# A change to a kernel

A Trainium2 kernel in Tile. Each change is traced through the code before it is run; then its result is given, and at the end why.

## The inputs

From the reference program:

~~~python
D_MODEL = 1024
BATCH = 1
SEQ = 1024
DEPTH = 1
CHUNK = 64
EPS = 1e-6
GLA_HEADS = 4
GLA_DK = 128
GLA_DV = 128
GLA_LOWRANK = 16
GLA_TAU = 16.0
GLA_QK = GLA_HEADS * GLA_DK
GLA_V = GLA_HEADS * GLA_DV
SGU_GROUPS = 4
SGU_GROUP_DIM = 128
SGU_BLOCK = 128
SGU_W = SGU_GROUPS * SGU_GROUP_DIM
PEER_HEADS = 8
PEER_DKEY = 256
PEER_NKEYS = 128
PEER_TOPK = 16
PEER_EXPERTS = PEER_NKEYS * PEER_NKEYS
PEER_TOKEN_BLOCK = 128
IN_COLS = (GLA_QK, GLA_QK, GLA_V, GLA_V, GLA_LOWRANK, SGU_W, SGU_W, D_MODEL, D_MODEL)
IN_WIDTH = sum(IN_COLS)
kernel_name = "hybrid_gla_sgu_peer_block"
_drawn_inputs = setup_inputs
def setup_inputs(seed: int = 0) -> dict:
    key = jax.random.key(seed)
    ks = jax.random.split(key, 24)
    f32 = jnp.float32
    L, D = DEPTH, D_MODEL
    nrm = lambda k, shape, scale: jax.random.normal(k, shape, f32) * scale
    return {
        "x": jax.random.normal(ks[0], (BATCH, SEQ, D), f32),
        "norm1_g": 1.0 + nrm(ks[1], (L, D), 0.02),
        "w_in": nrm(ks[2], (L, D, IN_WIDTH), D ** -0.5),
        "w_gate_up": nrm(ks[3], (L, GLA_LOWRANK, GLA_QK), GLA_LOWRANK ** -0.5),
        "b_gate": 1.0 + nrm(ks[4], (L, GLA_QK), 0.1),
        "gla_norm_g": 1.0 + nrm(ks[5], (L, GLA_V), 0.02),
        "sgu_ln_g": 1.0 + nrm(ks[6], (L, SGU_W), 0.02),
        "sgu_ln_b": nrm(ks[7], (L, SGU_W), 0.02),
        "sgu_w": nrm(ks[8], (L, SGU_GROUPS, SGU_BLOCK, SGU_BLOCK), 0.5 * SGU_BLOCK ** -0.5),
        "sgu_b": 1.0 + nrm(ks[9], (L, SGU_GROUPS, SGU_BLOCK), 0.02),
        "w_branch_a": nrm(ks[10], (L, GLA_V, D), GLA_V ** -0.5),
        "w_branch_b": nrm(ks[11], (L, SGU_W, D), SGU_W ** -0.5),
        "w_out": nrm(ks[12], (L, D, D), D ** -0.5),
        "norm2_g": 1.0 + nrm(ks[13], (L, D), 0.02),
        "peer_wq": nrm(ks[14], (L, D, PEER_HEADS * PEER_DKEY), D ** -0.5),
        "peer_k1": nrm(ks[15], (L, PEER_NKEYS, PEER_DKEY // 2), (PEER_DKEY // 2) ** -0.5),
        "peer_k2": nrm(ks[16], (L, PEER_NKEYS, PEER_DKEY // 2), (PEER_DKEY // 2) ** -0.5),
        "peer_u": nrm(ks[17], (L, PEER_EXPERTS, D), D ** -0.5),
        "peer_v": nrm(ks[18], (L, PEER_EXPERTS, D), PEER_HEADS ** -0.5),
        "final_g": 1.0 + nrm(ks[19], (D,), 0.02),
    }
def setup_inputs(seed=0):
    import zlib
    import numpy as np
    out = dict(_drawn_inputs(seed))
    spreads = {}
    factors = {'gla_norm_g': 64.664,
     'sgu_ln_g': 140.776,
     'sgu_ln_b': 138.804,
     'sgu_b': 65.345,
     'final_g': 22.737,
     'norm2_g': 20.09}
    for name, (base, spread) in spreads.items():
        noise = np.random.default_rng([zlib.crc32(name.encode()), seed]).standard_normal(out[name].shape)
        drawn = base * np.exp(spread * noise) if base else spread * noise
        out[name] = __import__('jax').numpy.asarray(drawn.astype(out[name].dtype))
    for name, factor in factors.items():
        out[name] = (out[name] * factor).astype(out[name].dtype)
    return out
~~~

## The kernel

This version passes the check below. Parts that the changes do not touch are left out, as marked.

~~~python
from contextlib import ExitStack
import concourse.bass as bass
import concourse.tile as tile
from concourse import mybir
from concourse.masks import make_identity
from concourse._compat import with_exitstack
F32 = mybir.dt.float32
F32R = mybir.dt.float32r
BF16 = mybir.dt.bfloat16
I32 = mybir.dt.int32
U32 = mybir.dt.uint32
AF = mybir.ActivationFunctionType
ALU = mybir.AluOpType
AX = mybir.AxisListType
SYNC = mybir.DependencyInfo(mybir.DependencyClass.Sync, mybir.DependencyReason.DATA)
NOSYNC = mybir.DependencyInfo(mybir.DependencyClass.NoSync, mybir.DependencyReason.DATA)
PSUM = bass.MemoryType.PSUM
DRAM = bass.MemoryType.DRAM
P = 128
T = 1024
D = 1024
DC = D // P
NBLK = T // P
EPS = 1e-6
HEADS = 8
TOPK = 16
HK = HEADS * TOPK
NEG = -3.0e38
GROUPS = ("gg", "ggd", "ddd")
HEAD = 72
GI = 4
GT = 32
G2 = 4
GVB = 6
RAWB = {"h": 3, "u": 2, "v": 2}
GUB = 5
GUX = 4
WZB = 2
ARB = 2
UAHEAD = (4, 2)
VAHEAD = 2
ROWV = (1, 3)
WRB = 2
TGB = 5
GAHEAD = 2
RATE_TOPK = 0.55
RATE_TOPK2 = 1.4
RATE_U = (0.35, 0.7, 0.65)
RATE_V = (0.2, 0.4, 0.3)
RATE_R = (0.25, 0.65)
RATE_G = 1.0
SCRATCH = 4096
RECTS = ((0, 1, 16), (1, 3, 8), (4, 4, 4), (8, 8, 1))
NCAND = sum(na * nb for _, na, nb in RECTS)
CH_SV, CH_K, CH_V, CH_R, CH_SU, CH_Q, CH_GA, CH_GB = 0, 4, 8, 12, 16, 20, 24, 32
@with_exitstack
def block_kernel(ctx: ExitStack, tc: tile.TileContext, a, out):
    nc = tc.nc
    kinds = "".join(GROUPS)
    DB = [b for b in range(NBLK) if kinds[b] == "d"]
    GB = [b for b in range(NBLK) if kinds[b] == "g"]
    ROWS = [GB[n] for n in ROWV]
    NB = len(DB)
    TB = NB * P
    const = ctx.enter_context(tc.tile_pool(name="const", bufs=1))
    keep = ctx.enter_context(tc.tile_pool(name="keep", bufs=1))
    dram = ctx.enter_context(tc.tile_pool(name="dram", bufs=1, space=DRAM))
    pmm = ctx.enter_context(tc.tile_pool(name="pmm", bufs=4, space=PSUM))
    gat = ctx.enter_context(tc.tile_pool(name="gat", bufs=1))
    fx0 = ctx.enter_context(ExitStack())
    pools = {"sm": fx0.enter_context(tc.tile_pool(name="psm", bufs=4, space=PSUM))}
    fr = fx0.enter_context(tc.tile_pool(name="fr", bufs=1))
    tkx = ctx.enter_context(ExitStack())
    kd = tkx.enter_context(tc.tile_pool(name="kd", bufs=1, side="right"))
    pools["gux"] = tkx.enter_context(tc.tile_pool(name="gux", bufs=1, side="right"))
    tk = tkx.enter_context(tc.tile_pool(name="tk", bufs=1, side="right"))
    ident = const.tile([P, P], F32, name="ident")
    make_identity(nc, ident)
    iota_f = const.tile([P, TOPK], BF16, name="iota_f")
    nc.gpsimd.iota(iota_f, pattern=[[1, TOPK]], base=0, channel_multiplier=0,
                   allow_small_or_imprecise_dtypes=True)
    h_d = [dram.tile([P, D], F32, name=f"h_d{b}") for b in range(NBLK)]
    n2_d = [dram.tile([P, D], F32, name=f"n2_d{b}") for b in range(NBLK)]
    s_d = [dram.tile([P, 2 * HEADS, P], F32, name=f"s_d{b}") for b in range(NBLK)]
    idx_f, ij, gate = {}, {}, {}
    for b in range(NBLK):
        if b in DB:
            ij[b] = kd.tile([P, 2, HK], F32, name=f"ij{b}")
        else:
            idx_f[b] = keep.tile([P, HK], F32, name=f"idx_f{b}")
        gate[b] = (kd if b in DB else keep).tile([P, HK], F32, name=f"gate{b}")
    g_d = {b: dram.tile([P // GT, P, P, GT], F32, name=f"g_d{b}") for b in DB}
    iota_r = const.tile([P, P], BF16, name="iota_r")
    nc.gpsimd.iota(iota_r, pattern=[[1, P]], base=0, channel_multiplier=0, allow_small_or_imprecise_dtypes=True)
    state0 = fr.tile([P, 4, P], F32, name="state", tag="state", bufs=2)
    nc.vector.memset(state0, 0.0)
    S = {"state": state0, "group": 0}
    last = {}
    def paced(ins):
        if "pe" in last:
            tc.add_manual_dep(ins.ins, last["pe"].name, SYNC, reason="pace")
        return ins.ins
    def queued(ins, engine):
        if engine in last:
            tc.add_manual_dep(ins.ins, last[engine].name, NOSYNC, reason="pace")
    def mm_ps(name):
        t = pmm.tile([P, 512], F32, name=name, tag="mm")
        return t
    def sm_ps(name):
        t = pools["sm"].tile([P, 512], F32, name=name, tag="sm")
        return t
    def rstd_of(pool, v, n, name):
        r = pool.tile([P, n], F32, name=name + "r", tag="nr", bufs=4)
        nc.vector.tensor_scalar(r.bitcast(I32), v.bitcast(I32), -0.5, float(0x5f3759df), op0=ALU.mult, op1=ALU.add)
        h = pool.tile([P, n], F32, name=name + "h", tag="nh", bufs=2)
        nc.vector.tensor_scalar(h, v, -0.5, None, op0=ALU.mult)
        q = pool.tile([P, n], F32, name=name + "q", tag="nq", bufs=2)
# ... lines 118 to 125 left out
    def var_tile(pool, n, name):
        return pool.tile([P, n], F32, name=name + "v", tag="nv", bufs=2)
    def square_half(pool, ss, x, half, junk):
        nc.scalar.activation(junk, x[:, half * 512:(half + 1) * 512], AF.Square, scale=D ** -0.5,
                             accum_out=ss[:, half:half + 1])
    def ss_tile(pool, name):
        return pool.tile([P, 2], F32, name=name + "ss", tag=name + "ss", bufs=4)
    def rstd_rows(pool, ss, name):
        v = var_tile(pool, 1, name)
        nc.vector.tensor_scalar(v, ss[:, 0:1], ss[:, 1:2], EPS, op0=ALU.add, op1=ALU.add)
        return rstd_of(pool, v, 1, name)
    def scale_rows(o, x, r, g):
        for half in range(2):
            hs = slice(half * 512, (half + 1) * 512)
            nc.vector.scalar_tensor_tensor(o[:, hs], x[:, hs], r, g[:, hs], op0=ALU.mult, op1=ALU.mult)
    def transpose_split(src, hi, lo, nch):
        for c0 in range(0, nch, 4):
            ps = sm_ps("tp")
            for c in range(4):
                nc.tensor.transpose(ps[:, c * P:(c + 1) * P], src[:, (c0 + c) * P:(c0 + c + 1) * P], ident)
            pv = ps.rearrange("p (c t) -> p c t", c=4)
            nc.scalar.activation(hi[:, c0:c0 + 4, :], pv, AF.Copy)
            nc.vector.tensor_tensor(lo[:, c0:c0 + 4, :], pv, hi[:, c0:c0 + 4, :].bitcast(F32), op=ALU.subtract)
    kT = const.tile([P, 2, P], F32, name="kT")
    wgb = fr.tile([17, 512], F32, name="wgb")
    wga = wgb
    mask = fr.tile([P, P], F32, name="mask")
# ... lines 153 to 156 left out
    ind = fr.tile([P, 2], F32, name="ind")
# ... lines 158 to 160 left out
    def bcast_row(pool, src, n, name, tag=None, bufs=1):
        t = pool.tile([P, n], F32, name=name, tag=tag or name, bufs=bufs)
        nc.sync.dma_start(t, src.to_broadcast([P, n]))
        return t
    wal = fr.tile([P, DC, 16], F32, name="wal")
    wsp = fr.tile([P, 4, P], F32, name="wsp")
    lnT = fr.tile([P, 2, 4], F32, name="lnT")
    sgb = fr.tile([P, 512], F32, name="sgb")
    gout = fr.tile([P, 512], F32, name="gout")
    def load_constants():
# ... lines 171 to 177 left out
        ones = fr.tile([P, P], F32, name="ones")
# ... lines 179 to 187 left out
    def front_all(groups, pump, after_group):
        TGM = max(len(g) for g in groups) * P
        fx = ExitStack()
        fp = fx.enter_context(tc.tile_pool(name="fp", bufs=1))
        wp = fx.enter_context(tc.tile_pool(name="wp", bufs=2))
        wk = fx.enter_context(tc.tile_pool(name="wk", bufs=2))
        def load_w(src, c0, n):
            hi = wp.tile([P, DC, n * P], F32R, name="whi", tag="whi")
            lo = wp.tile([P, DC, n * P], F32R, name="wlo", tag="wlo")
            for j in range(n):
                raw = wp.tile([P, DC, P], F32, name="wraw", tag="wraw", bufs=WRB)
                nc.sync.dma_start(raw, src[c0 + j])
                sl = slice(j * P, (j + 1) * P)
                nc.scalar.activation(hi[:, :, sl], raw, AF.Copy)
                eng = nc.gpsimd if S["group"] else nc.vector
                eng.tensor_tensor(lo[:, :, sl], raw, hi[:, :, sl].bitcast(F32), op=ALU.subtract)
            return hi, lo
        def mm3(ps, lh, ll, rh, rl, n, stop=True):
            for c in range(n):
                nc.tensor.matmul(ps, lh(c), rh(c), start=c == 0, stop=False)
                nc.tensor.matmul(ps, lh(c), rl(c), start=False, stop=False)
                mm = nc.tensor.matmul(ps, ll(c), rh(c), start=False, stop=stop and c == n - 1)
            last["pe"] = mm.ins
            pump(n * 3 * ps.shape[-1] / 2400.0)
        def pair(name, tag, n, TG):
            hi = fp.tile([P, n, TGM], F32R, name=name + "h", tag=tag + "h")
            lo = fp.tile([P, n, TGM], F32R, name=name + "l", tag=tag + "l")
            return hi[:, :, :TG], lo[:, :, :TG]
# ... lines 216 to 230 left out
        def proj_tr(G, src, c0, n, evac, m):
            mh, ml = m
            TG = G["TG"]
            for c2 in range(0, n, 2):
                hi, lo = load_w(src, c0 + c2, 2)
                for j in range(2):
                    sl = slice(j * P, (j + 1) * P)
                    ps = mm_ps("pt")
                    mm3(ps[:, :TG], lambda c: hi[:, c, sl], lambda c: lo[:, c, sl],
                        lambda c: mh[:, c, :], lambda c: ml[:, c, :], DC)
                    evac(c2 + j, ps[:, :TG])
        def per_block(G, name, tag):
            pairs = [fp.tile([P, 2, 512], F32, name=name, tag=f"{tag}{b}") for b in range(0, G["nb"], 2)]
            return [pairs[b // 2][:, b % 2, :] for b in range(G["nb"])]
        def sq():
            t = wk.tile([P, 512], BF16, name="sq", tag="sq", bufs=1)
            return t
        def norm1_load(G):
            G["kv"] = []
            xq = fp.tile([P, 1, D], F32, name="xq", tag="q")
            for b in range(G["nb"]):
                x = xq[:, b, :] if b < 1 else fp.tile([P, D], F32, name="xs", tag=f"s{2 * b - 2}")
                t0 = (G["g0"] + b) * P
                nc.sync.dma_start(x, a["x"][t0:t0 + P, :])
                G["kv"].append(x)
                if b == 0:
                    G["g1"] = bcast_row(fp, a["g1"], D, "g1", "grow")
        def norm1_rows(G, b):
            x = G["kv"][b]
            ss = ss_tile(wk, "r1")
            for half in range(2):
                square_half(wk, ss, x, half, sq())
            scale_rows(x, x, rstd_rows(wk, ss, "r1"), G["g1"])
        def norm1_tr(G):
            G["n1"] = pair("n1", "nA", DC, G["TG"])
            for b in range(G["nb"]):
                bl = slice(b * P, (b + 1) * P)
                transpose_split(G["kv"][b], G["n1"][0][:, :, bl], G["n1"][1][:, :, bl], DC)
        def sv_proj(G):
            G["sv"] = per_block(G, "sv", "s")
            proj_nat(G, a["wt"], CH_SV, lambda b, sl, ps: nc.scalar.activation(
                G["sv"][b][:, sl], ps, AF.Gelu_apprx_tanh), G["n1"])
        def sgu_block(G, b):
            sv, su, (ybh, ybl) = G["sv"][b], G["su"], G["yb"]
            st = wk.tile([P, 6], F32, name="st", tag="st")
            nc.vector.bn_stats(st, sv)
            mv = wk.tile([P, 2], F32, name="mv", tag="mv")
# ... lines 278 to 295 left out
        def decay_block(G, b):
            bl = slice(b * P, (b + 1) * P)
            zp = sm_ps("zp")
            nc.tensor.matmul(zp, G["alr"][:, bl], wga, start=True, stop=True)
            la = G["scr"][:, b, :]
            z = G["scr"][:, G["nb"] + b, :]
            nc.scalar.activation(z, zp, AF.Copy)
            nc.vector.scalar_tensor_tensor(la, z, -1.0, z, op0=ALU.mult, op1=ALU.min)
            return z, la
        def decay_ln(zl, la):
            nc.scalar.activation(la, la, AF.Exp)
            nc.scalar.activation(la, la, AF.Ln, bias=1.0)
            for z, l in zl:
                nc.vector.scalar_tensor_tensor(l, z, 0.0, l, op0=ALU.min, op1=ALU.subtract)
        def decay_rest(G, b, la):
            sp = sm_ps("sp")
            nc.tensor.matmul(sp, mask, la, start=True, stop=True)
            nc.scalar.activation(G["kd"][b], sp, AF.Exp, scale=1.0 / 16.0)
            tp = sm_ps("tot")
            for h in range(4):
                nc.tensor.matmul(tp[:, h * 2:h * 2 + 2], la[:, h * P:(h + 1) * P], ind, start=True, stop=True)
            dec = fp.tile([P, 8], F32, name="dec", tag=f"dec{b}")
            nc.scalar.activation(dec, tp[:, 0:8], AF.Exp, scale=1.0 / 16.0)
            G["dec"].append(dec)
        def state_block(G, b):
            kd, vv, dec = G["kd"][b], G["vv"][b], G["dec"][b]
            op = sm_ps("op")
            for ch in range(2):
# ... lines 324 to 328 left out
                new = fr.tile([P, 4, P], F32, name="state", tag="state", bufs=2)
# ... lines 330 to 338 left out
            ss = wk.tile([P, 4], F32, name="oss", tag="oss")
# ... lines 340 to 349 left out
        def branches(G):
            TG, nb, n1 = G["TG"], G["nb"], G["n1"]
            su = fp.tile([P, 4, TGM], F32, name="su", tag="q")
# ... lines 353 to 355 left out
            alr = fp.tile([17, TGM], F32, name="alr")
            nc.vector.memset(alr, 1.0)
            wah = wp.tile([P, DC, P], F32R, name="wah", tag="whi")
            wall = wp.tile([P, DC, P], F32R, name="wall", tag="wlo")
# ... lines 360 to 368 left out
            kvt = fp.tile([P, nb, D], F32, name="kv", tag="nBh")
            kv = [kvt[:, b, :] for b in range(nb)]
            G["scr"] = fp.tile([P, 2 * nb, 512], F32, name="scr", tag="nBl")
# ... lines 372 to 383 left out
            qT = fp.tile([P, 4, TGM], F32, name="qT", tag="q")
# ... lines 385 to 390 left out
            def r_evac(b, sl, ps):
                th = G["scr"][:, b, sl]
                nc.scalar.activation(th, ps, AF.Tanh, scale=0.5)
                rs = G["rs"][b][:, sl]
                nc.vector.scalar_tensor_tensor(rs, th, 1.0, ps, op0=ALU.add, op1=ALU.mult)
                nc.vector.tensor_tensor(rs, rs, gout[:, sl], op=ALU.mult)
# ... lines 397 to 402 left out
        def merge(G, nxt):
# ... lines 404 to 408 left out
            for c2 in range(0, DC, 2):
                tgs = {}
                for br, base in ((0, CH_GA), (1, CH_GB)):
                    def g_evac(j, ps):
                        tg = wk.tile([P, TGM], F32, name="tg", tag="tg", bufs=TGB)
                        nc.scalar.activation(tg[:, :TG], ps, AF.Tanh, scale=0.5)
                        tgs[br, j] = tg[:, :TG]
# ... lines 416 to 435 left out
            ht = [fp.tile([P, D], F32, name="ht", tag=("yah", "yal", "ybh", "ybl")[b]) for b in range(nb)]
# ... lines 437 to 442 left out
            def n2_tr(b):
                bl = slice(b * P, (b + 1) * P)
                transpose_split(ht[b], G["n2"][0][:, :, bl], G["n2"][1][:, :, bl], DC)
            for q2 in range(2):
                def o_evac(b, sl, ps):
                    hs = ht[b][:, q2 * 512 + sl.start:q2 * 512 + sl.stop]
                    nc.vector.scalar_tensor_tensor(hs, ps, 0.5, hs, op0=ALU.mult, op1=ALU.add)
                    if sl.start:
                        square_half(wk, ss[b], ht[b], q2, sq())
                    if q2 and sl.start:
                        nc.sync.dma_start(h_d[G["g0"] + b], ht[b])
                        scale_rows(ht[b], ht[b], rstd_rows(wk, ss[b], "r2"), g2)
                        nc.sync.dma_start(n2_d[G["g0"] + b], ht[b])
                        if not nxt and b:
                            n2_tr(b - 1)
# ... lines 458 to 463 left out
        def queries(G):
            TG, nb = G["TG"], G["nb"]
            late = []
            def scores():
                c, qp = late.pop(0)
                G["heads"] = (c + 1) // 2
                sps = sm_ps("sps")
                for b in range(nb):
                    nc.tensor.matmul(sps[:, b * P:(b + 1) * P], qp[:, b * P:(b + 1) * P], kT[:, c % 2, :],
                                     start=True, stop=True)
                sc = wk.tile([P, TGM], F32, name="sc", tag="tg", bufs=TGB)
                nc.scalar.activation(sc[:, :TG], sps[:, :TG], AF.Copy)
                for b in range(nb):
                    nc.sync.dma_start(s_d[G["g0"] + b][:, c, :], sc[:, b * P:(b + 1) * P])
            def q_evac(c, ps):
                qp = wk.tile([P, TGM], F32, name="qp", tag="tg", bufs=TGB)
                nc.scalar.activation(qp[:, :TG], ps, AF.Copy)
                if late:
                    scores()
                late.append((c, qp))
            proj_tr(G, a["wq"], 0, 2 * HEADS, q_evac, G["n2"])
            scores()
        Gs, g0 = [], 0
# ... lines 487 to 503 left out
    def top16(v, ix, s):
        n = s.shape[-1]
        nc.vector.max(v[:, 0:8], s)
        nc.vector.max_index(ix[:, 0:8], v[:, 0:8], s)
        s2 = tk.tile([P, P], F32, name="s2")
        nc.vector.match_replace(out=s2[:, :n], in_to_replace=v[:, 0:8], in_values=s, imm_value=NEG)
        nc.vector.max(v[:, 8:16], s2[:, :n])
        nc.vector.max_index(ix[:, 8:16], v[:, 8:16], s2[:, :n])
    def topk_steps(b, G):
        vals = tk.tile([P, HK], F32, name="vals")
        pos = tk.tile([P, HK], U32, name="pos")
        ix = tk.tile([P, 2, HK], U32, name="ix")
        xi = tk.tile([P, 2, HK], BF16, name="xi")
        ab = tk.tile([P, 2, HK], BF16, name="ab")
        yz = ij[b] if b in DB else tk.tile([P, 2, HK], F32, name="yz")
        sm = tk.tile([P, HEADS], F32, name="sm")
        rc = tk.tile([P, HEADS], F32, name="rc")
        v = tk.tile([P, HEADS, 2, TOPK], F32, name="v")
        cd = tk.tile([P, HEADS, NCAND], F32, name="cd")
        for h in range(HEADS):
# ... lines 524 to 526 left out
            s = tk.tile([P, 2, P], F32, name="s")
# ... lines 528 to 561 left out
        for h0 in range(0, HEADS, nh):
            hk = slice(h0 * TOPK, (h0 + nh) * TOPK)
            for half in range(2):
                eq = tk.tile([P, TOPK, nh * TOPK], BF16, name="eq", tag="cd")
                sh = [P, TOPK, nh * TOPK]
                nc.vector.tensor_tensor(eq, ab[:, half, hk].unsqueeze(1).to_broadcast(sh),
                                        iota_f.unsqueeze(2).to_broadcast(sh), op=ALU.is_equal)
                e4 = eq.rearrange("p j (h k) -> p j h k", h=nh)
                nc.vector.tensor_tensor(e4, e4, xi[:, half, hk].rearrange("p (h j) -> p j h", h=nh).unsqueeze(3)
                                        .to_broadcast([P, TOPK, nh, TOPK]), op=ALU.mult)
                nc.vector.tensor_reduce(yz[:, half, hk], eq.rearrange("p j k -> p k j"), axis=AX.X, op=ALU.add)
                yield 3.2
        if b in GB:
            nc.vector.scalar_tensor_tensor(idx_f[b], y, float(P), z, op0=ALU.mult, op1=ALU.add)
        g = gate[b].rearrange("p (h k) -> p h k", h=HEADS)
        vb = vals.rearrange("p (h k) -> p h k", h=HEADS)
        nc.vector.tensor_tensor(g, vb, vb[:, :, 0:1].to_broadcast([P, HEADS, TOPK]), op=ALU.subtract)
        nc.scalar.activation(gate[b], gate[b], AF.Exp)
        nc.vector.tensor_reduce(sm, g, axis=AX.X, op=ALU.add)
        nc.vector.reciprocal(rc, sm)
        nc.vector.tensor_tensor(g, g, rc.unsqueeze(2).to_broadcast([P, HEADS, TOPK]), op=ALU.mult)
        decoded.add(b)
        yield 1.5
    def gate_steps(gb, b):
        while b not in decoded:
            yield WAIT
        tp = sm_ps("gtp")
        for n, src in enumerate((ij[b][:, 0, :], ij[b][:, 1, :], gate[b])):
            queued(nc.tensor.transpose(tp[:, n * P:(n + 1) * P], src, ident), "pe")
        T = gb.tile([P, 3, P], F32, name="gT")
        queued(nc.scalar.activation(T[:, 0:3, :].rearrange("p n t -> p (n t)"), tp[:, 0:3 * P], AF.Copy), "act")
        yield 1.0
        st, late = [None], []
        def product():
            q, J, W = late.pop(0)
            ps = sm_ps("gp")
            for x in range(4):
                queued(nc.tensor.matmul(ps[:, x * P:(x + 1) * P], J[:, x, :], W[:, x, :], start=True, stop=True), "pe")
            t0 = 4 * q % GT
            if t0 == 0:
                st[0] = gb.tile([P, P, GT], F32, name="gst", bufs=3)
            queued(nc.scalar.activation(st[0][:, :, t0:t0 + 4], ps.rearrange("p (t i) -> p i t", t=4), AF.Copy), "act")
            if t0 + 4 == GT:
                nc.sync.dma_start(g_d[b][4 * q // GT], st[0])
        for q in range(P // 4):
            J = gb.tile([P, 4, P], F32, name="gJ", bufs=GAHEAD + 1)
            W = gb.tile([P, 4, P], F32, name="gW", bufs=GAHEAD + 1)
            qs = slice(4 * q, 4 * q + 4)
            queued(nc.vector.tensor_tensor(J, T[:, 1, qs].unsqueeze(2).to_broadcast([P, 4, P]),
                                           iota_r.unsqueeze(1).to_broadcast([P, 4, P]), op=ALU.is_equal), "dve")
            queued(nc.vector.tensor_tensor(W, T[:, 0, qs].unsqueeze(2).to_broadcast([P, 4, P]),
                                           iota_r.unsqueeze(1).to_broadcast([P, 4, P]), op=ALU.is_equal), "dve")
            for x in range(4):
                t = 4 * q + x
                queued(nc.scalar.activation(W[:, x, :], W[:, x, :], AF.Copy, scale=T[:, 2, t:t + 1]), "act")
            late.append((q, J, W))
            if len(late) > GAHEAD:
                product()
            yield 2.3
        while late:
            product()
        yield 0
    def finish(pool, b, x, fg, junk):
        ss = ss_tile(pool, "rf")
        for half in range(2):
            square_half(pool, ss, x, half, junk[:, half * 512:(half + 1) * 512])
        scale_rows(x, x, rstd_rows(pool, ss, "rf"), fg)
        nc.sync.dma_start(out[b * P:(b + 1) * P, :], x)
    ws, iTs, iis, wz, hvs, turn = {}, {}, {}, [], {}, [0]
    def start_v(gv):
        pools["gatv"] = gv
        for r in range(WZB):
            wz.append(gv.tile([P, 4, 64], F32, name=f"wz{r}"))
            nc.gpsimd.memset(wz[r], 0.0)
    def gv_tile():
        return pools["gatv"].tile([P, D], F32, name="gv", bufs=GVB)
    def gu_tile():
        turn[0] += 1
        if "gux" in pools and turn[0] % (GUB + GUX) < GUX:
            return pools["gux"].tile([P, D], F32, name="gux", bufs=GUX)
        return gat.tile([P, D], F32, name="gu", bufs=GUB)
    def final_g():
        return bcast_row(pools["gatv"], a["gf"], D, "fg", "gv", GVB)
    def gather_steps():
        def u_steps(b):
            while b not in decoded:
                yield WAIT
            ii = gat.tile([P, HK], I32, name="ii", bufs=2)
            nc.vector.tensor_copy(ii, idx_f[b])
            n2 = gat.tile([P, D], F32, name="gn2")
            nc.sync.dma_start(n2, n2_d[b])
            hv = hvs[b] = gat.tile([P, HK], F32, name="hv", bufs=4)
            us = []
            def dot():
                u, k = us.pop(0)
                queued(nc.vector.scalar_tensor_tensor(u, u, 1.0, n2, op0=ALU.mult, op1=ALU.mult,
                                                      accum_out=hv[:, k:k + 1]), "dve")
            def flush():
                while us:
                    dot()
            S["flush"] = flush
            iis[b] = ii
            for k in range(HK):
                u = gu_tile()
                paced(nc.gpsimd.indirect_dma_start(out=u, out_offset=None, in_=a["pu"],
                                                   in_offset=bass.IndirectOffsetOnAxis(ap=ii[:, k:k + 1], axis=0)))
                us.append((u, k))
                if len(us) > UAHEAD["gux" not in pools]:
                    dot()
                yield 1.4
            while us:
                dot()
            ws[b] = None
            yield 0
        def weights_of(b):
            gv = pools["gatv"]
            w = gv.tile([P, HK], F32, name="w", bufs=2)
            nc.scalar.activation(w, hvs[b], AF.Gelu_apprx_tanh)
            nc.vector.tensor_tensor(w, w, gate[b], op=ALU.mult)
            ws[b] = w
            if b in ROWS:
                return
            tp = mm_ps("wtp")
            queued(nc.tensor.transpose(tp[:, 0:P], idx_f[b], ident), "pe")
            iTs[b] = gv.tile([P, P], I32, name="iT", bufs=2)
            queued(nc.scalar.activation(iTs[b], tp[:, 0:P], AF.Copy), "act")
            tp = mm_ps("wtp")
            queued(nc.tensor.transpose(tp[:, 0:P], w, ident), "pe")
            wT = gv.tile([P, 32, 4], F32, name="wT", bufs=2)
            queued(nc.scalar.activation(wT.rearrange("p t g -> p g t"),
                                        tp[:, 0:P].rearrange("p (g t) -> p g t", g=4), AF.Copy), "act")
            ws[b] = wT
        def v_rows(b):
            weights_of(b)
            w = ws[b]
            res = gat.tile([P, D], F32, name="rh", tag="gu", bufs=GUB)
            nc.sync.dma_start(res, h_d[b])
            acc = pools["pr"].tile([P, 2, 512], F32, name="racc").rearrange("p a d -> p (a d)")
            vs, src = [], [res]
            def add():
                v, k = vs.pop(0)
                o = res_out() if k == HK - 1 else acc
                queued(nc.vector.scalar_tensor_tensor(o, v, w[:, k:k + 1], src[0], op0=ALU.mult, op1=ALU.add), "dve")
                src[0] = o
            def res_out():
                return gat.tile([P, D], F32, name="rres", tag="gu", bufs=GUB)
            for k in range(HK):
                v = gv_tile() if k % 2 else gat.tile([P, D], F32, name="gr", tag="gu", bufs=GUB)
                paced(nc.gpsimd.indirect_dma_start(out=v, out_offset=None, in_=a["pv"],
                                                   in_offset=bass.IndirectOffsetOnAxis(ap=iis[b][:, k:k + 1], axis=0)))
                vs.append((v, k))
                if len(vs) > (VAHEAD if q_v.its or q_u.its else 2 * VAHEAD):
                    add()
                yield 1.4
            while vs:
                add()
            finish(gat, b, src[0], final_g(), acc)
            yield 0
        def v_steps(b):
            acc = pools["gv"].tile([P, 2, 512], F32, name="gacc")
            def weights(r):
                z = wz[r % WZB]
                queued(nc.scalar.activation(z[:, :, 31:32], ws[b][:, r, :].unsqueeze(2), AF.Copy), "act")
            def products(r, g0, vs):
                z = wz[r % WZB]
                for dh in range(2):
                    for x, v in enumerate(vs):
                        g = g0 + x
                        queued(nc.tensor.matmul(acc[32 * g:32 * g + 32, dh, :], z[:, g, 31 - r:63 - r],
                                                v[:, dh * 512:(dh + 1) * 512], start=r == 0, stop=r == 31,
                                                tile_position=(0, 32 * g)), "pe")
            weights_of(b)
            prev = None
            for n in range(64):
                r, g0 = n // 2, n % 2 * 2
                if g0 == 0:
                    weights(r)
                vs = []
                for g in (g0, g0 + 1):
                    v = gv_tile()
                    t = 32 * g + r
                    paced(nc.gpsimd.indirect_dma_start(out=v, out_offset=None, in_=a["pv"],
                                                       in_offset=bass.IndirectOffsetOnAxis(ap=iTs[b][:, t:t + 1], axis=0)))
                    vs.append(v)
                    yield 1.4
                if prev is not None:
                    products(*prev)
                prev = r, g0, vs
            products(*prev)
            yield 0
            res = gat.tile([P, D], F32, name="gres", tag="gu", bufs=GUB)
            nc.sync.dma_start(res, h_d[b])
            flat = acc.rearrange("p a d -> p (a d)")
            nc.vector.tensor_tensor(res, res, flat, op=ALU.add)
            finish(gat, b, res, final_g(), flat)
            yield 0
        def all_u():
            for b in GB:
                yield from u_steps(b)
            q_r.rate = RATE_R[1]
        def all_r():
            for b in ROWS:
                while b not in ws or "pr" not in pools:
                    yield WAIT
                yield from v_rows(b)
        def all_v():
            for b in GB:
                if b not in ROWS:
                    while b not in ws or "gatv" not in pools:
                        yield WAIT
                    yield from v_steps(b)
        return all_u(), all_v(), all_r()
    queues = []
    WAIT = object()
    class Queue:
        def __init__(self, rate, turns=False):
            self.its, self.rate, self.credit, self.turns = [], rate, 0.0, turns
            queues.append(self)
        def run(self, us):
            self.credit = min(self.credit, 0.0) + us * self.rate if not self.its else self.credit + us * self.rate
            waits = 0
            while self.its and self.credit > 0 and waits < len(self.its):
                c = next(self.its[0], None)
                if c is None:
                    self.its.pop(0)
                    continue
                if c is WAIT:
                    waits += 1
                else:
                    waits = 0
                    self.credit -= c
                if self.turns:
                    self.its.append(self.its.pop(0))
            if waits:
                self.credit = min(self.credit, 0.0)
    def pump(us):
        for q in queues:
            q.run(us)
    def drain():
        while any(q.its for q in queues):
            pump(10.0)
    def dense(pump):
        TP = TB // 2 if TB > 512 else TB
        NP = TB // TP
        with tc.tile_pool(name="dn", bufs=1) as dn, ExitStack() as dvx:
            nh = dn.tile([P, DC, TB], F32R, name="dnh")
            nl = dn.tile([P, DC, TB], F32R, name="dnl")
            raws = {}
            def split(pool, dst, src):
                n = 2 if dst == "u" else GI
                hi = pool.tile([P, D], F32R, name=dst + "h", tag=dst + "h", bufs=n)
                lo = pool.tile([P, D], F32R, name=dst + "l", tag=dst + "l", bufs=n)
                raw = raws[dst].tile([P, D], F32, name="raw" + dst, bufs=RAWB["h" if raws["u"] is not raws.get("v") else dst])
                nc.sync.dma_start(raw, src)
                nc.scalar.activation(hi, raw, AF.Copy)
                last["dve"] = nc.vector.tensor_tensor(lo, raw, hi.bitcast(F32), op=ALU.subtract).ins
                return hi, lo
            a_d = [dram.tile([P, TB], F32, name=f"a_d{i}") for i in range(HEAD)]
            def h_phase(i):
                uh, ul = split(dn, "u", a["ut"][i])
                A = dn.tile([P, TB], F32, name="A", bufs=2)
                for p in range(NP):
                    ts_ = slice(p * TP, (p + 1) * TP)
                    ps = mm_ps("hp")
                    for c in range(DC):
                        cs = slice(c * P, (c + 1) * P)
                        nc.tensor.matmul(ps[:, :TP], uh[:, cs], nh[:, c, ts_], start=c == 0, stop=False)
                        nc.tensor.matmul(ps[:, :TP], uh[:, cs], nl[:, c, ts_], start=False, stop=False)
                        mm = nc.tensor.matmul(ps[:, :TP], ul[:, cs], nh[:, c, ts_], start=False, stop=c == DC - 1)
                    last["pe"] = mm.ins
                    last["act"] = nc.scalar.activation(A[:, ts_], ps[:, :TP], AF.Gelu_apprx_tanh).ins
                    pump(DC * 3 * (TP / 2400.0 + 0.012))
                return A
            with tc.tile_pool(name="gb", bufs=1) as gb:
                raws["u"] = gb
                q_g = Queue(RATE_G)
                q_g.its.extend(gate_steps(gb, b) for b in DB)
                for bb in range(NB):
                    n2 = gb.tile([P, D], F32, name="dn2", tag="gst", bufs=3)
                    nc.sync.dma_start(n2, n2_d[DB[bb]])
                    bl = slice(bb * P, (bb + 1) * P)
                    transpose_split(n2, nh[:, :, bl], nl[:, :, bl], DC)
                for i in range(HEAD):
                    nc.sync.dma_start(a_d[i], h_phase(i))
                while q_g.its or q_topk.its:
                    q_topk.run(5.0)
                    q_g.run(5.0)
            del pools["gux"]
            S["flush"]()
            tkx.close()
            fx1.close()
            pools["pr"] = px.enter_context(tc.tile_pool(name="pr", bufs=1, space=PSUM))
            q_u.rate, q_v.rate = RATE_U[2], RATE_V[2]
            dv = raws["u"] = raws["v"] = dvx.enter_context(tc.tile_pool(name="dv", bufs=1))
            acc = [dv.tile([P, D], F32, name=f"dacc{b}") for b in range(NB)]
            for b in range(NB):
                nc.sync.dma_start(acc[b], h_d[DB[b]])
            held = {}
            def gates(i):
                at = i // G2
                if held.get("at") != at:
                    G = dv.tile([P, NB, P // GT, G2, GT], F32, name="G", bufs=2)
                    for s in range(NB):
                        nc.sync.dma_start(G[:, s].rearrange("p q i t -> p q (i t)"),
                                          g_d[DB[s]][:, :, at * G2:(at + 1) * G2, :].rearrange("q j i t -> j q (i t)"))
                    held["at"], held["G"] = at, G
                return held["G"][:, :, :, i % G2, :]
            def gated(i, A):
                G = gates(i)
                ah = dv.tile([P, TB], F32R, name="ah", bufs=GI + 1)
                al = dv.tile([P, TB], F32R, name="al", bufs=GI + 1)
                v = A.rearrange("p (s q t) -> p s q t", s=NB, q=P // GT)
                nc.vector.tensor_tensor(v, v, G, op=ALU.mult)
                last["act"] = nc.scalar.activation(ah, A, AF.Copy).ins
                last["dve"] = nc.vector.tensor_tensor(al, A, ah.bitcast(F32), op=ALU.subtract).ins
                return ah, al
            def v_phase(group, done=lambda b: None):
                for b in range(NB):
                    bl = slice(b * P, (b + 1) * P)
                    for dh in range(2):
                        ds_ = slice(dh * 512, (dh + 1) * 512)
                        ps = mm_ps("vp")
                        n = len(group)
                        for x, (ah, al, vh, vl) in enumerate(group):
                            nc.tensor.matmul(ps, ah[:, bl], vh[:, ds_], start=x == 0, stop=False)
                            nc.tensor.matmul(ps, ah[:, bl], vl[:, ds_], start=False, stop=False)
                            mm = nc.tensor.matmul(ps, al[:, bl], vh[:, ds_], start=False, stop=x == n - 1)
                        last["pe"] = mm.ins
                        pump(n * 3 * (512 / 2400.0 + 0.014))
                        last["dve"] = nc.vector.tensor_tensor(acc[b][:, ds_], acc[b][:, ds_], ps, op=ALU.add).ins
                    done(b)
            pairs = sorted(range(P // G2), key=lambda n: (n + 0.5) / HEAD if n * G2 < HEAD
                           else (n - HEAD // G2 + 0.5) / (P - HEAD))
            order = [n * G2 + x for n in pairs for x in range(G2)]
            prev, cur = None, []
            for n, i in enumerate(order):
                if i < HEAD:
                    A = dv.tile([P, TB], F32, name="Ar", bufs=ARB)
                    nc.sync.dma_start(A, a_d[i])
                else:
                    A = h_phase(i)
                ah, al = gated(i, A)
                if not cur and prev is not None:
                    v_phase(prev)
                vh, vl = split(dv, "v", a["pv"][i * P:(i + 1) * P, :])
                cur.append((ah, al, vh, vl))
                if len(cur) == GI or n == P - 1:
                    prev, cur = cur, []
            fg = bcast_row(dn, a["gf"], D, "fg", "uh", 2)
            v_phase(prev, lambda b: finish(dn, DB[b], acc[b], fg,
                                           dv.tile([P, D], F32, name="fj", tag="rawu", bufs=RAWB["u"])))
    q_topk, q_u, q_v, q_r = Queue(RATE_TOPK), Queue(RATE_U[0]), Queue(RATE_V[0]), Queue(RATE_R[0])
    decoded = set()
    def after_group(G):
        q_topk.its.extend(topk_steps(b, G) for b in range(G["g0"], G["g0"] + G["nb"]))
    for q, it in zip((q_u, q_v, q_r), gather_steps()):
        q.its.append(it)
    fx = front_all(GROUPS, pump, after_group)
    fx.close()
    fx0.close()
    q_topk.rate, q_u.rate, q_v.rate = RATE_TOPK2, RATE_U[1], RATE_V[1]
    with tc.tile_pool(name="pgv", bufs=1, space=PSUM) as pgv, ExitStack() as px:
        pools["gv"] = pgv
        fx1 = px.enter_context(ExitStack())
        pools["sm"] = fx1.enter_context(tc.tile_pool(name="psm2", bufs=2, space=PSUM))
        start_v(ctx.enter_context(tc.tile_pool(name="gatv", bufs=1)))
# ... lines 928 to 930 left out
def layouts(i):
    import numpy as np
    def c(x):
        return np.ascontiguousarray(x)
    def chunks(w):
        n = w.shape[1] // P
        return c(w.reshape(DC, P, n, P).transpose(2, 1, 0, 3))
    r = {k: np.asarray(v) for k, v in i.items()}
    w = r["w_in"][0]
    q, k, v, rr, al, su, sv, ga, gb = np.split(w, np.cumsum([512, 512, 512, 512, 16, 512, 512, 1024])[:8], axis=1)
    wt = chunks(np.concatenate([sv, k, v, rr, su, q, ga, gb], axis=1))
    wab = np.concatenate([r["w_branch_a"][0], r["w_branch_b"][0]], axis=0)
    u = r["peer_u"][0]
    return {
        "x": c(r["x"][0]),
        "wt": wt,
        "walr": c(al.reshape(DC, P, 16).transpose(1, 0, 2)),
        "w_ga": c(np.concatenate([r["w_gate_up"][0], r["b_gate"]], axis=0)),
        "wab": chunks(wab),
        "wo": chunks(r["w_out"][0]),
        "wq": chunks(r["peer_wq"][0]),
        "kT": c(np.stack([r["peer_k1"][0].T, r["peer_k2"][0].T], axis=1)),
        "g1": c(r["norm1_g"]),
        "g2": c(r["norm2_g"]),
        "gf": c(r["final_g"][None]),
        "lnT": c(np.stack([r["sgu_ln_g"], r["sgu_ln_b"]]).reshape(2, 4, P).transpose(2, 0, 1)),
        "gla_g": c(r["gla_norm_g"]),
# ... lines 958 to 963 left out
def kernel(**inputs):
# ... lines 965 to 968 left out
    for name, x in layouts(inputs).items():
        arrays["in_" + name] = x
        args[name] = nc.dram_tensor("in_" + name, x.shape, mybir.dt.from_np(x.dtype), kind="ExternalInput").ap()
    y = nc.dram_tensor("out_y", (T, D), F32, kind="ExternalOutput").ap()
# ... lines 973 to 977 left out
~~~

## The check

Each version is built for the chip and then run in the instruction-level simulator with its race detector on. The run must end, and the outputs must be finite and agree with the reference within bounds. A version can fail by a data race, a semaphore race, a deadlock, NaN or inf, wrong values, a read of memory that it has not written, or a refusal by the build. The simulator fills memory that was never written with NaN and refuses most reads of bytes that still belong to an earlier tile. Tile gives a tile its slot at its first write; tiles of one tag take their slots in the order in which the code first writes them, while other ready work may be reordered; a deadlock over slots is found when the kernel is built.

## Change 1, to the kernel above

~~~diff
--- before.py
+++ after.py
@@ -26,28 +26,24 @@
 TOPK = 16
 HK = HEADS * TOPK
 NEG = -3.0e38
-GROUPS = ("gg", "ggd", "ddd")
+GROUPS = ("gg", "gdd", "ddd")
 HEAD = 72
 GI = 4
 GT = 32
 G2 = 4
-GVB = 6
-RAWB = {"h": 3, "u": 2, "v": 2}
+GVB = 3
+RAWB = 3
 GUB = 5
 GUX = 4
-WZB = 2
-ARB = 2
 UAHEAD = (4, 2)
 VAHEAD = 2
-ROWV = (1, 3)
 WRB = 2
 TGB = 5
 GAHEAD = 2
 RATE_TOPK = 0.55
 RATE_TOPK2 = 1.4
-RATE_U = (0.35, 0.7, 0.65)
-RATE_V = (0.2, 0.4, 0.3)
-RATE_R = (0.25, 0.65)
+RATE_U = (0.35, 0.7, 0.4)
+RATE_R = (0.4, 0.6)
 RATE_G = 1.0
 SCRATCH = 4096
 RECTS = ((0, 1, 16), (1, 3, 8), (4, 4, 4), (8, 8, 1))
@@ -59,7 +55,6 @@
     kinds = "".join(GROUPS)
     DB = [b for b in range(NBLK) if kinds[b] == "d"]
     GB = [b for b in range(NBLK) if kinds[b] == "g"]
-    ROWS = [GB[n] for n in ROWV]
     NB = len(DB)
     TB = NB * P
     const = ctx.enter_context(tc.tile_pool(name="const", bufs=1))
@@ -599,7 +594,7 @@
                 queued(nc.tensor.matmul(ps[:, x * P:(x + 1) * P], J[:, x, :], W[:, x, :], start=True, stop=True), "pe")
             t0 = 4 * q % GT
             if t0 == 0:
-                st[0] = gb.tile([P, P, GT], F32, name="gst", bufs=3)
+                st[0] = gb.tile([P, P, GT], F32, name="gst", bufs=2)
             queued(nc.scalar.activation(st[0][:, :, t0:t0 + 4], ps.rearrange("p (t i) -> p i t", t=4), AF.Copy), "act")
             if t0 + 4 == GT:
                 nc.sync.dma_start(g_d[b][4 * q // GT], st[0])
@@ -627,12 +622,9 @@
             square_half(pool, ss, x, half, junk[:, half * 512:(half + 1) * 512])
         scale_rows(x, x, rstd_rows(pool, ss, "rf"), fg)
         nc.sync.dma_start(out[b * P:(b + 1) * P, :], x)
-    ws, iTs, iis, wz, hvs, turn = {}, {}, {}, [], {}, [0]
+    ws, iis, hvs, turn = {}, {}, {}, [0]
     def start_v(gv):
         pools["gatv"] = gv
-        for r in range(WZB):
-            wz.append(gv.tile([P, 4, 64], F32, name=f"wz{r}"))
-            nc.gpsimd.memset(wz[r], 0.0)
     def gv_tile():
         return pools["gatv"].tile([P, D], F32, name="gv", bufs=GVB)
     def gu_tile():
@@ -679,18 +671,6 @@
             nc.scalar.activation(w, hvs[b], AF.Gelu_apprx_tanh)
             nc.vector.tensor_tensor(w, w, gate[b], op=ALU.mult)
             ws[b] = w
-            if b in ROWS:
-                return
-            tp = mm_ps("wtp")
-            queued(nc.tensor.transpose(tp[:, 0:P], idx_f[b], ident), "pe")
-            iTs[b] = gv.tile([P, P], I32, name="iT", bufs=2)
-            queued(nc.scalar.activation(iTs[b], tp[:, 0:P], AF.Copy), "act")
-            tp = mm_ps("wtp")
-            queued(nc.tensor.transpose(tp[:, 0:P], w, ident), "pe")
-            wT = gv.tile([P, 32, 4], F32, name="wT", bufs=2)
-            queued(nc.scalar.activation(wT.rearrange("p t g -> p g t"),
-                                        tp[:, 0:P].rearrange("p (g t) -> p g t", g=4), AF.Copy), "act")
-            ws[b] = wT
         def v_rows(b):
             weights_of(b)
             w = ws[b]
@@ -710,67 +690,23 @@
                 paced(nc.gpsimd.indirect_dma_start(out=v, out_offset=None, in_=a["pv"],
                                                    in_offset=bass.IndirectOffsetOnAxis(ap=iis[b][:, k:k + 1], axis=0)))
                 vs.append((v, k))
-                if len(vs) > (VAHEAD if q_v.its or q_u.its else 2 * VAHEAD):
+                if len(vs) > (VAHEAD if q_u.its else 2 * VAHEAD):
                     add()
                 yield 1.4
             while vs:
                 add()
             finish(gat, b, src[0], final_g(), acc)
             yield 0
-        def v_steps(b):
-            acc = pools["gv"].tile([P, 2, 512], F32, name="gacc")
-            def weights(r):
-                z = wz[r % WZB]
-                queued(nc.scalar.activation(z[:, :, 31:32], ws[b][:, r, :].unsqueeze(2), AF.Copy), "act")
-            def products(r, g0, vs):
-                z = wz[r % WZB]
-                for dh in range(2):
-                    for x, v in enumerate(vs):
-                        g = g0 + x
-                        queued(nc.tensor.matmul(acc[32 * g:32 * g + 32, dh, :], z[:, g, 31 - r:63 - r],
-                                                v[:, dh * 512:(dh + 1) * 512], start=r == 0, stop=r == 31,
-                                                tile_position=(0, 32 * g)), "pe")
-            weights_of(b)
-            prev = None
-            for n in range(64):
-                r, g0 = n // 2, n % 2 * 2
-                if g0 == 0:
-                    weights(r)
-                vs = []
-                for g in (g0, g0 + 1):
-                    v = gv_tile()
-                    t = 32 * g + r
-                    paced(nc.gpsimd.indirect_dma_start(out=v, out_offset=None, in_=a["pv"],
-                                                       in_offset=bass.IndirectOffsetOnAxis(ap=iTs[b][:, t:t + 1], axis=0)))
-                    vs.append(v)
-                    yield 1.4
-                if prev is not None:
-                    products(*prev)
-                prev = r, g0, vs
-            products(*prev)
-            yield 0
-            res = gat.tile([P, D], F32, name="gres", tag="gu", bufs=GUB)
-            nc.sync.dma_start(res, h_d[b])
-            flat = acc.rearrange("p a d -> p (a d)")
-            nc.vector.tensor_tensor(res, res, flat, op=ALU.add)
-            finish(gat, b, res, final_g(), flat)
-            yield 0
         def all_u():
             for b in GB:
                 yield from u_steps(b)
             q_r.rate = RATE_R[1]
         def all_r():
-            for b in ROWS:
+            for b in GB:
                 while b not in ws or "pr" not in pools:
                     yield WAIT
                 yield from v_rows(b)
-        def all_v():
-            for b in GB:
-                if b not in ROWS:
-                    while b not in ws or "gatv" not in pools:
-                        yield WAIT
-                    yield from v_steps(b)
-        return all_u(), all_v(), all_r()
+        return all_u(), all_r()
     queues = []
     WAIT = object()
     class Queue:
@@ -811,7 +747,7 @@
                 n = 2 if dst == "u" else GI
                 hi = pool.tile([P, D], F32R, name=dst + "h", tag=dst + "h", bufs=n)
                 lo = pool.tile([P, D], F32R, name=dst + "l", tag=dst + "l", bufs=n)
-                raw = raws[dst].tile([P, D], F32, name="raw" + dst, bufs=RAWB["h" if raws["u"] is not raws.get("v") else dst])
+                raw = raws[dst].tile([P, D], F32, name="raw" + dst, tag="raw", bufs=RAWB)
                 nc.sync.dma_start(raw, src)
                 nc.scalar.activation(hi, raw, AF.Copy)
                 last["dve"] = nc.vector.tensor_tensor(lo, raw, hi.bitcast(F32), op=ALU.subtract).ins
@@ -819,7 +755,7 @@
             a_d = [dram.tile([P, TB], F32, name=f"a_d{i}") for i in range(HEAD)]
             def h_phase(i):
                 uh, ul = split(dn, "u", a["ut"][i])
-                A = dn.tile([P, TB], F32, name="A", bufs=2)
+                A = dn.tile([P, TB], F32, name="A", bufs=3)
                 for p in range(NP):
                     ts_ = slice(p * TP, (p + 1) * TP)
                     ps = mm_ps("hp")
@@ -837,7 +773,7 @@
                 q_g = Queue(RATE_G)
                 q_g.its.extend(gate_steps(gb, b) for b in DB)
                 for bb in range(NB):
-                    n2 = gb.tile([P, D], F32, name="dn2", tag="gst", bufs=3)
+                    n2 = gb.tile([P, D], F32, name="dn2", tag="gst", bufs=2)
                     nc.sync.dma_start(n2, n2_d[DB[bb]])
                     bl = slice(bb * P, (bb + 1) * P)
                     transpose_split(n2, nh[:, :, bl], nl[:, :, bl], DC)
@@ -851,7 +787,7 @@
             tkx.close()
             fx1.close()
             pools["pr"] = px.enter_context(tc.tile_pool(name="pr", bufs=1, space=PSUM))
-            q_u.rate, q_v.rate = RATE_U[2], RATE_V[2]
+            q_u.rate = RATE_U[2]
             dv = raws["u"] = raws["v"] = dvx.enter_context(tc.tile_pool(name="dv", bufs=1))
             acc = [dv.tile([P, D], F32, name=f"dacc{b}") for b in range(NB)]
             for b in range(NB):
@@ -896,7 +832,7 @@
             prev, cur = None, []
             for n, i in enumerate(order):
                 if i < HEAD:
-                    A = dv.tile([P, TB], F32, name="Ar", bufs=ARB)
+                    A = dn.tile([P, TB], F32, name="Ar", tag="A", bufs=3)
                     nc.sync.dma_start(A, a_d[i])
                 else:
                     A = h_phase(i)
@@ -909,21 +845,20 @@
                     prev, cur = cur, []
             fg = bcast_row(dn, a["gf"], D, "fg", "uh", 2)
             v_phase(prev, lambda b: finish(dn, DB[b], acc[b], fg,
-                                           dv.tile([P, D], F32, name="fj", tag="rawu", bufs=RAWB["u"])))
-    q_topk, q_u, q_v, q_r = Queue(RATE_TOPK), Queue(RATE_U[0]), Queue(RATE_V[0]), Queue(RATE_R[0])
+                                           dv.tile([P, D], F32, name="fj", tag="raw", bufs=RAWB)))
+    q_topk, q_u, q_r = Queue(RATE_TOPK), Queue(RATE_U[0]), Queue(RATE_R[0])
     decoded = set()
     def after_group(G):
         q_topk.its.extend(topk_steps(b, G) for b in range(G["g0"], G["g0"] + G["nb"]))
-    for q, it in zip((q_u, q_v, q_r), gather_steps()):
+    for q, it in zip((q_u, q_r), gather_steps()):
         q.its.append(it)
     fx = front_all(GROUPS, pump, after_group)
     fx.close()
     fx0.close()
-    q_topk.rate, q_u.rate, q_v.rate = RATE_TOPK2, RATE_U[1], RATE_V[1]
-    with tc.tile_pool(name="pgv", bufs=1, space=PSUM) as pgv, ExitStack() as px:
-        pools["gv"] = pgv
+    q_topk.rate, q_u.rate = RATE_TOPK2, RATE_U[1]
+    with ExitStack() as px:
         fx1 = px.enter_context(ExitStack())
-        pools["sm"] = fx1.enter_context(tc.tile_pool(name="psm2", bufs=2, space=PSUM))
+        pools["sm"] = fx1.enter_context(tc.tile_pool(name="psm2", bufs=4, space=PSUM))
         start_v(ctx.enter_context(tc.tile_pool(name="gatv", bufs=1)))
         dense(pump)
         last.clear()
~~~

### Trace

1. The diff in order.
 - Constants: GROUPS gives GB=[0,1,2], DB=[3..7], NB=5, TB=640. GVB goes 6→3, RAWB becomes 3, and RATE_U/RATE_R change. ROWS goes.
 - `gst` bufs 3→2 (two sites).
 - `wz`, `iTs`, `wT`, `v_steps`, `all_v` and q_v are removed.
 - `all_r` now runs `v_rows` for every block of GB.
 - `raw` becomes one tag with 3 slots. `A` gets 3 slots, and `Ar` joins tag "A" in `dn`. `fj` moves to tag "raw".
 - The pgv PSUM pool goes, and psm2 goes 2→4 banks.

2. Shapes. TB=640 is above 512, so TP=320 and NP=2, and `ps[:, :TP]` takes 1280 bytes of a 2 KiB bank. `nh` is 8*640*4=20480 bytes. `G` is 5*4*4*32*4=10240 bytes per slot, and `A.rearrange(... s=NB, q=4)` gives t=32, which matches GT. All legal.

3. PSUM. pmm holds 4 banks and psm2 4, together 8 of 8. `pr` opens after `fx1.close()` and takes 2 banks freed by psm2. It fits.

4. SBUF in the `dv` phase, in bytes.
 - dv: acc 20480, G 20480, ah/al 25600, vh/vl 32768, raw 12288; sum 111616.
 - dn: 40960 + 16384 + 7680 = 65024.
 - gat: about 27700. gatv: 12288 + 1024 = 13312. const about 1824, keep 3072.
 - The total is about 222548. The same sum for the passing version: dv 106496, dn 53248, gat 27700, gatv 29696, const+keep 5920, about 223060. The new total is about 500 bytes smaller, under the same limit (SCRATCH=4096 suggests a smaller descriptor carveout than the usual 16 KiB). No refusal for space is visible.

5. `gv` with 3 slots: can `v_rows` need a fourth? With q_u empty the threshold is 2*VAHEAD=4, so at most five entries are pending, k-4..k. Odd k use `gv`: k-4, k-2, k, three tiles. Tile k-6 was already added when k-2 was appended. `final_g()` is written after all adds are traced. It fits exactly.

6. `gu` with 5 slots, while q_u still runs: u holds two between steps and three at the moment of a gather. `v_rows` at its start holds `res` and gr0; k=2 brings gr2, then add(0) frees res and gr0. Peak: u2+res+gr0+gr2=5. In code order this tag never needs a sixth.

7. `raw`, `A`, `gst`. `split` reads raw twice at once, then it is free. `fj` is first written after the last split. `Ar` and h_phase's `A` are consumed in `gated` in the same trip, so three slots suffice. `gst` with 2: `dn2` tiles are read by transposes before the next, and `st[0]` is drained by one DMA. These close.

8. Removed waits. `v_steps` took its indices from `iTs[b]`, a transposed copy of `idx_f[b]`. Now every gather of block 0, 1 and 2 in `v_rows` reads `iis[b][:, k:k + 1]`. `iis[b]` is `ii = gat.tile([P, HK], I32, name="ii", bufs=2)`: two slots. Formerly only blocks 1 and 3 kept their `ii` past `u_steps`; ii0 and ii2 were free as soon as their own u gathers were done. Now ii0, ii1 and ii2 are all needed until their `v_rows`. Question: is ii2 written in the code before `v_rows(0)` or `v_rows(1)` has been traced to its end?

9. The time of `v_rows(0)`. `all_r` yields WAIT until `"pr" in pools`, set after all HEAD=72 h_phases. So no v_rows gather is traced before that.

10. The time of `u_steps(2)`. Each u block costs 128*1.4=179.2 credit, so blocks 0 and 1 cost 358.4. One h_phase pumps 2*24*(320/2400+0.012)=6.98 us, 72 of them about 502 us, at rate 0.7 about 351 credit. Thus under 8 credit from the front suffices.
 Front: one block needs about 72 output chunks at 8*3*128/2400=1.28 us, near 92 us; groups 1 and 2 (six blocks) pump about 550 us, at rate 0.35 up to 193 credit once block 0 is decoded. Part of the topk costs is left out. Even with 125 credit per topk block at 0.55, block 0 is decoded about 227 us in, leaving about 114 credit for u. Blocks 0 and 1 then finish near 350 us into the HEAD phase, and block 2 would be decoded by then. So `u_steps(2)` starts, and traces its `tensor_copy(ii, idx_f[b])` and many gathers, before `pr` exists.
 Had it slipped past that point, u at 0.4 and r at 0.4 would still bring ii2 before `v_rows(0)` ended, since it would need more than 179 credit still owing on blocks 0 and 1.

11. What ii2 waits for. Both slots hold ii0 and ii1. Their release depends on all accessors, which include 128 gathers of `v_rows(0)` or of `v_rows(1)`. That lies later in the code, which alone is no cycle, since other ready work may go ahead.

12. Can `v_rows(0)` go ahead? Its `res` and its even-k tiles `gr` use tag "gu", the tag of u_steps' `gu` tiles. Tiles of one tag are first written in code order. The `gu` tiles of block 2 (five of each nine turns in the gux phase) were traced earlier, so their gathers come first. Those gathers read `ii[:, k:k + 1]` of ii2.
 Chain: ii2's write ← release of ii0 ← gather k=0 of `v_rows(0)` into `gr` ← turn in tag "gu" after block 2's `gu` gathers ← ii2's write. Through ii1 the chain is the same, as `v_rows(1)` also uses "gu" later. It closes on itself.

13. Remaining places. `hv` has 4 slots for three blocks, `w` 2 slots used one after the other. `S["flush"]` traces the pending dots of block 2, adding accessors that never become ready. Nothing there breaks the cycle. The queue rates and left-out topk costs only move the moment of step 10.

14. Weighing. No race or wrong operand shows on the printed lines. The two-slot `ii` tag with three long-lived tiles forms a slot cycle on every schedule that keeps tag order. The forecast is a deadlock, found when the kernel is built. The remaining doubt is the unprinted topk costs.

Verdict before the run: it deadlocks (chance of passing: 9 in 100).

### Result

The version deadlocked.

~~~text
DeadlockException: Deadlock detected!
Tile ii_16833 (needed by I-16834, InstTensorCopy from kernel.py::642) is waiting for a slot of tag 'ii' (without tag= or offset=, a tile's tag is its name) of pool 'gat' (bufs=2); all of that tag's slots are held by ii_11888, ii_4235.
Tile Ar_20180 (needed by I-20181, InstDMACopy from kernel.py::836) is waiting for a slot of tag 'A' of pool 'dn' (bufs=3); all of that tag's slots are held by Ar_20135, Ar_20154, Ar_20167.
If the tiles on a line above must be live at the same time, raise bufs= for their tag or give some of them another tag.
  line 908, in kernel: with tile.TileContext(nc, schedule_with_timeline_sim=True) as tc:
~~~

## Trying a fix

Steps 8 to 12 found this fault. The message's ii_16833 is block 2's `ii`; its holders ii_4235 and ii_11888 belong to blocks 0 and 1, in the two slots of `gat`. Routing every block through `v_rows` demands three slots. The `Ar_20180` line is likely a consequence.

~~~diff
--- before.py
+++ after.py
@@ -639,9 +639,9 @@
             while b not in decoded:
                 yield WAIT
-            ii = gat.tile([P, HK], I32, name="ii", bufs=2)
+            ii = gat.tile([P, HK], I32, name="ii", bufs=3)
             nc.vector.tensor_copy(ii, idx_f[b])
             n2 = gat.tile([P, D], F32, name="gn2")
             nc.sync.dma_start(n2, n2_d[b])
-            hv = hvs[b] = gat.tile([P, HK], F32, name="hv", bufs=4)
+            hv = hvs[b] = gat.tile([P, HK], F32, name="hv", bufs=3)
             us = []
             def dot():
~~~

Each of the three GB blocks gets its own `ii` slot, so block 2's index copy waits for no `v_rows` gather. `hv` drops from 4 slots to 3, still one per block; its 512 bytes pay for the new `ii` slot and `gat` keeps its size. The tags `gu` and `gv` fit exactly by steps 5 and 6. The remaining risk is a second cycle behind `Ar`, or left-out lines, which weighs less than the clean closure. Chance of passing: 83 in 100.

The patched version passed the check.

The pass confirms that three `ii` slots, together with three for `hv`, close the slot cycle and fit. The patch cures the fault and keeps every part of the change. It gives up only the spare `hv` slot, which three blocks do not use. The need of the `hv` line is not proven. The `Ar` line was gone as well; the patched version was not run on a chip.

## Why change 1 failed

The rule that decides the case is given with the check: tiles of one tag are first written in the order in which the code writes them. It turns a late reader of `ii` into a cycle, because that reader's own output takes its turn in tag "gu".

Before the change only `ROWS` (blocks 1 and 3) used `iis` in `v_rows`. Blocks 0 and 2 gathered their v rows through `iTs` and freed `ii` after their u gathers, so two slots were enough.

On a chip. The build stops while the instructions are being ordered, so no program exists and nothing reaches a chip.

The trace in hindsight. The forecast of the trace was right. Step 8 found the longer life of the `ii` tiles, and step 12 decided it by closing the cycle through tag "gu". The result settles the doubt of step 10, which rested on left-out topk costs: a third `ii` was indeed asked for while two were held. Step 7 closed tag `A`, and the message shows an `Ar` waiting there; the patched version left that tag alone and passed, so the line came from the stall. By step 4's count the third `ii` slot adds 512 bytes and the dropped `hv` slot takes 512 away, so its sum of 222548 bytes stands, and the patched version built.

To carry over. When a change gives a tile a later reader, count how many tiles of its tag are then live at once against `bufs`, and check whether the late reader's own output shares a tag with earlier work that needs the missing slot.
